# A change to a kernel

A Trainium2 kernel in Tile. Each change is traced through the code before it is run; then its result is given, and at the end why.

## The inputs

From the reference program:

~~~python
D_MODEL = 1024
BATCH = 1
SEQ = 512
DEPTH = 1
PLE_DIM = 256
D_POOL = 512
POOL_WINDOWS = (2, 4, 8, 16)
N_POOL_GROUPS = len(POOL_WINDOWS)
POOL_GROUP = D_POOL // N_POOL_GROUPS
D_ATTN = D_MODEL - D_POOL
N_HEADS = 8
HEAD_DIM = D_ATTN // N_HEADS
MOBA_BLOCK = 256
MOBA_TOPK = 3
Q_CHUNK = 32
NUM_BUCKETS = 32
MAX_DISTANCE = 128
D_FF = 2816
CONV_WIDTH = 3
EPS = 1e-6
D_IN = D_POOL + 3 * D_ATTN
kernel_name = "hybrid_pool_moba_convffn_block"
_drawn_inputs = setup_inputs
def setup_inputs(seed: int = 0) -> dict:
    key = jax.random.key(seed)
    ks = jax.random.split(key, 20)
    f32 = jnp.float32
    nrm = lambda k, shape, s: jax.random.normal(k, shape, f32) * s
    gain = lambda k: 1.0 + nrm(k, (DEPTH, D_MODEL), 0.05)
    return {
        "x": nrm(ks[0], (BATCH, SEQ, D_MODEL), 1.0),
        "p": nrm(ks[1], (DEPTH, BATCH, SEQ, PLE_DIM), 1.0),
        "rel_bias": nrm(ks[2], (NUM_BUCKETS, N_HEADS), 0.5),
        "g_mix_pre": gain(ks[3]),
        "g_mix_post": gain(ks[4]),
        "g_ffn_pre": gain(ks[5]),
        "g_ffn_post": gain(ks[6]),
        "w_in": nrm(ks[7], (DEPTH, D_MODEL, D_IN), D_MODEL ** -0.5),
        "w_pool": nrm(ks[8], (DEPTH, N_POOL_GROUPS, POOL_GROUP, POOL_GROUP), POOL_GROUP ** -0.5),
        "pool_scale": 1.0 + nrm(ks[9], (DEPTH, D_POOL), 0.1),
        "w_out": nrm(ks[10], (DEPTH, D_MODEL, D_MODEL), D_MODEL ** -0.5),
        "w_up": nrm(ks[11], (DEPTH, D_MODEL, 2 * D_FF), D_MODEL ** -0.5),
        "conv_w": nrm(ks[12], (DEPTH, CONV_WIDTH, D_FF), CONV_WIDTH ** -0.5),
        "conv_b": nrm(ks[13], (DEPTH, D_FF), 0.02),
        "w_down": nrm(ks[14], (DEPTH, D_FF, D_MODEL), D_FF ** -0.5),
        "w_ple": nrm(ks[15], (DEPTH, PLE_DIM, D_MODEL), PLE_DIM ** -0.5),
        "w_ple_gate": nrm(ks[16], (DEPTH, D_MODEL, D_MODEL), D_MODEL ** -0.5),
    }
def setup_inputs(seed=0):
    import zlib
    import numpy as np
    out = dict(_drawn_inputs(seed))
    spreads = {}
    factors = {'conv_b': 5.198}
    for name, (base, spread) in spreads.items():
        noise = np.random.default_rng([zlib.crc32(name.encode()), seed]).standard_normal(out[name].shape)
        drawn = base * np.exp(spread * noise) if base else spread * noise
        out[name] = __import__('jax').numpy.asarray(drawn.astype(out[name].dtype))
    for name, factor in factors.items():
        out[name] = (out[name] * factor).astype(out[name].dtype)
    return out
~~~

## The kernel

This version passes the check below.

~~~python
import math
from contextlib import ExitStack
import numpy as np
import concourse.bass as bass
import concourse.tile as tile
from concourse import mybir
from concourse._compat import with_exitstack
from concourse.masks import make_identity
F32 = mybir.dt.float32
F32R = mybir.dt.float32r
AF = mybir.ActivationFunctionType
ALU = mybir.AluOpType
PSUM = bass.MemoryType.PSUM
DRAM = bass.MemoryType.DRAM
P = 128
S = 512
D = 1024
NT = S // P
KD = D // P
PLE = 256
H = 8
DH = 64
FF = 2816
NF = FF // P
EPS = 1e-6
VW = 640
MASKED = 3.0e38
GELU_C = math.sqrt(2.0 / math.pi)
GELU_A = 0.044715
NK = NF // 2
_PAIRS = [range(k, min(k + 2, NK)) for k in range(0, NK, 2)]
def _staggered(lead, trail, lag):
    n = len(_PAIRS)
    return [(i, _PAIRS[j - d]) for j in range(n + lag) for d, ps in ((0, lead), (lag, trail)) if 0 <= j - d < n
            for i in ps]
GROUPS = _staggered((1, 5), (2,), 1) + _staggered((3, 6), (), 0) + _staggered((4,), (7,), 2)
class _Weights:
    RAW, PAIRS = 2, 6
    def __init__(self, nc, pool):
        self.nc, self.pool = nc, pool
        self.chunks, self.raw, self.pairs = [], {}, {}
        self.loaded = self.split = self.used = 0
    def cols(self, w, col):
        self.chunks.append(([w[:, col:col + 256].rearrange("(k p) c -> p k c", p=P)], 2))
    def rows(self, w, k0, n, col, width):
        src = w[k0 * P:(k0 + n) * P, col:col + width]
        self.chunks.append(([src.rearrange("(k p) c -> p k c", p=P)], 1))
    def blocks(self, *srcs):
        self.chunks.append((srcs, 0))
    def load(self, between=None):
        c = self.loaded
        srcs, axis = self.chunks[c]
        raw = self.pool.tile([P, 2048], F32, tag="raw", name=f"raw{c}", bufs=self.RAW)
        if axis == 0:
            self.raw[c] = raw.rearrange("p (s a b) -> p s a b", s=2, a=2)
            for s, src in enumerate(srcs):
                self.nc.sync.dma_start(self.raw[c][:, s, :src.shape[1], :], src)
        else:
            src = srcs[0]
            self.raw[c] = raw.rearrange("p (a b) -> p a b", a=src.shape[1])
            n = 2 if c < 2 else 1
            step = src.shape[1] // n
            for i in range(n):
                part = slice(i * step, (i + 1) * step)
                self.nc.sync.dma_start(self.raw[c][:, part, :], src[:, part, :])
                if between is not None:
                    between(i)
        self.loaded += 1
    def ahead(self, n):
        while self.split < min(self.used + n, 2 * len(self.chunks)):
            c, s = divmod(self.split, 2)
            while self.loaded <= c:
                self.load()
            raw, (srcs, axis) = self.raw[c], self.chunks[c]
            if axis == 0:
                view = raw[:, s, :srcs[s].shape[1], :]
            else:
                half = raw.shape[axis] // 2
                part = slice(s * half, (s + 1) * half)
                view = raw[:, part, :] if axis == 1 else raw[:, :, part]
            pair = []
            for kind in "hl":
                t = self.pool.tile([P, 1024], F32R, tag="w" + kind, name=f"w{kind}{self.split}", bufs=self.PAIRS)
                size = view.shape[1] * view.shape[2]
                pair.append(t[:, :size].rearrange("p (a b) -> p a b", a=view.shape[1]))
            self.nc.scalar.copy(pair[0], view)
            self.nc.vector.tensor_sub(pair[1], view, pair[0].bitcast(F32))
            self.pairs[self.split] = pair
            self.split += 1
            if s == 1:
                del self.raw[c]
                while self.loaded < min(c + 1 + self.RAW, len(self.chunks)):
                    self.load()
    def take(self):
        self.ahead(1)
        self.used += 1
        return self.pairs.pop(self.used - 1)
@with_exitstack
def hybrid_layer(ctx, tc, x, p, rel_bias, g_mix_pre, g_mix_post, g_ffn_pre, g_ffn_post, w_in, w_pool,
                 pool_scale, w_out, w_up, conv_w, conv_b, w_down, w_ple, w_ple_gate, onehot, out):
    nc = tc.nc
    act, dve, pool, pe, sp = nc.scalar, nc.vector, nc.gpsimd, nc.tensor, nc.sync
    const = ctx.enter_context(tc.tile_pool(name="const", bufs=1))
    small = ctx.enter_context(tc.tile_pool(name="small", bufs=6))
    keep = ctx.enter_context(tc.tile_pool(name="keep", bufs=1))
    wts = ctx.enter_context(tc.tile_pool(name="wts", bufs=1))
    psum = ctx.enter_context(tc.tile_pool(name="psum", bufs=1, space=PSUM))
    dram = ctx.enter_context(tc.tile_pool(name="dram", bufs=1, space=DRAM))
    banks = {"mm": 2, "s": 3, "pt": 3}
    def bank(name, tag="mm"):
        return psum.tile([P, 512], F32, tag=tag, name=name, bufs=banks[tag])
    W = _Weights(nc, wts)
    for k0 in (0, 4):
        W.rows(w_in, k0, 4, 1536, 512)
    W.cols(w_in, 512)
    W.cols(w_in, 1024)
    W.cols(w_in, 0)
    W.cols(w_in, 768)
    W.cols(w_in, 1280)
    W.cols(w_in, 256)
    for n in range(2):
        for k0 in (0, 4):
            W.rows(w_out, k0, 4, 512 * n, 512)
    for fb in range(NF // 2):
        W.cols(w_up, 256 * fb)
        W.cols(w_up, FF + 256 * fb)
    tsum = dram.tile([P, NK, 4, 512], F32, name="tsum")
    def down_block(i, ks):
        place = {5: 1, 6: 3, 7: 0, 4: 2}
        if i in place:
            return tsum[:, ks[0]:ks[-1] + 1, place[i], :]
        row, n = {1: (0, 0), 2: (NK, 0), 3: (NK, 1)}[i]
        src = w_down[(row + ks[0]) * P:(row + ks[-1] + 1) * P, n * 512:(n + 1) * 512]
        return src.rearrange("(k p) c -> p k c", p=P)
    for g in range(0, len(GROUPS), 2):
        W.blocks(*(down_block(*group) for group in GROUPS[g:g + 2]))
    W.rows(w_ple, 0, 2, 0, D)
    for n in range(2):
        for k0 in (0, 4):
            W.rows(w_ple_gate, k0, 4, 512 * n, 512)
    def mm3(o, st, mv, first, last, more=False):
        pe.matmul(o, st[1], mv[0], start=first, stop=False, skip_group_check=more)
        pe.matmul(o, st[0], mv[1], start=False, stop=False, skip_group_check=more)
        pe.matmul(o, st[0], mv[0], start=False, stop=last, skip_group_check=more)
    def split(pair, src):
        act.copy(pair[0], src)
        dve.tensor_sub(pair[1], src, pair[0].bitcast(F32))
    ident = const.tile([P, P], F32, name="ident")
    make_identity(nc, ident)
    cols = const.tile([P, 4 * NF + 4], F32, name="cols")
    cw = cols[:, :4 * NF].rearrange("p (w f) -> p w f", w=4)
    pscale = cols[:, 4 * NF:]
    mhalf = const.tile([P, 1], F32, name="mhalf")
    pool.memset(mhalf, -0.5)
    def gains(pl, g, name):
        t = pl.tile([P, D], F32, name=name)
        pool.dma_start(t, bass.AP(tensor=g.tensor, offset=g.offset, ap=[[0, P], [1, D]]))
        return t
    def mean_square(src, junk, name):
        ms = small.tile([P, 1], F32, tag="ms", name=name)
        act.activation(junk, src, AF.Square, scale=D ** -0.5, accum_out=ms)
        return ms
    def rstd_of(ms, name, add=EPS):
        r = small.tile([P, 1], F32, tag="rstd", name=name)
        pool.tensor_scalar(r, ms, add, None, op0=ALU.add)
        pool.tensor_tensor(out=r, in0=r, in1=mhalf, op=ALU.pow)
        return r
    hT = [keep.tile([P, NT, KD, P], F32R, tag=f"hT{i}", name=f"hT{i}") for i in range(2)]
    def put_transposed(t, src, tag):
        for c in range(2):
            ps = bank(f"tr{t}_{c}", tag)
            for k in range(4):
                pe.transpose(ps[:, k * P:(k + 1) * P], src[:, (4 * c + k) * P:(4 * c + k + 1) * P], ident)
            split([q[:, t, 4 * c:4 * c + 4] for q in hT], ps.rearrange("p (k q) -> p k q", k=4))
    def h_moving(k, half=None):
        part = slice(0, NT) if half is None else slice(2 * half, 2 * half + 2)
        return [q[:, part, k, :] for q in hT]
    def h_stationary(t, k):
        return [q[:, t, k, :] for q in hT]
    def token_product(o, t, subs, ks, first, last, st):
        for k in ks:
            mm3(o, st(t, k), [q[:, k % 2, :] for q in subs[k // 2]], first and k == ks[0], last and k == ks[-1])
    ph1 = ExitStack()
    yt_pool = ph1.enter_context(tc.tile_pool(name="yt", bufs=1, side="right"))
    yT = [yt_pool.tile([P, KD, S], F32R, name=f"yT{i}") for i in range(2)]
    at = ExitStack()
    ap_ = at.enter_context(tc.tile_pool(name="attn", bufs=1, reuse_waits="tile"))
    V = ap_.tile([P, NT, H // 2, 2, 2, DH], F32R, name="V")
    T = ap_.tile([P, H, S], F32, name="T")
    early_ctx = ExitStack()
    early = early_ctx.enter_context(tc.tile_pool(name="early", bufs=1))
    ones = early.tile([1, P], F32, name="ones")
    pool.memset(ones, 1.0)
    g_row = early.tile([1, D], F32, name="g_row")
    xs = [early.tile([P, D], F32, name=f"xa{t}") for t in range(NT)]
    def load_x(t):
        sp.dma_start(xs[t], x[t * P:(t + 1) * P, :])
    sp.dma_start(g_row, bass.AP(tensor=g_mix_pre.tensor, offset=g_mix_pre.offset, ap=[[0, 1], [1, D]]))
    load_x(0)
    W.load(lambda i: load_x(1) if i == 1 else None)
    W.load(lambda i: load_x(2) if i == 1 else None)
    load_x(3)
    oh = early.tile([32, VW], F32, name="oh")
    pool.dma_start(oh, onehot)
    rb = early.tile([32, H], F32, name="rb")
    pool.dma_start(rb, rel_bias)
    W.load()
    rows = early.tile([4 * NF + 4, P], F32, name="rows")
    sp.dma_start(rows[:3 * NF], conv_w.rearrange("w (f p) -> (w f) p", p=P))
    sp.dma_start(rows[3 * NF:4 * NF], conv_b.rearrange("(f p) -> f p", p=P))
    sp.dma_start(rows[4 * NF:], pool_scale.rearrange("(g p) -> g p", p=P))
    idle = bank("idle", "mm")
    def busy(n):
        for _ in range(n):
            pe.transpose(idle[:, :P], ident, ident)
    busy(8)
    g_ps = [bank(f"g_pre{c}", "s") for c in range(2)]
    for c in range(2):
        pe.matmul(g_ps[c], ones, g_row[:, c * 512:(c + 1) * 512], start=True, stop=True)
    busy(5)
    hn = {}
    def first_norm(t):
        hn[t] = early.tile([P, D], F32, tag="hn", name=f"hn{t}", bufs=2)
        r = rstd_of(mean_square(xs[t], hn[t], f"msx{t}"), f"rx{t}")
        for c in range(2):
            part = slice(c * 512, (c + 1) * 512)
            dve.scalar_tensor_tensor(hn[t][:, part], xs[t][:, part], r, g_ps[c], op0=ALU.mult, op1=ALU.mult)
    vps = {}
    def keep_values(t):
        v = vps[t].rearrange("p (g e d) -> p g e d", e=2, d=DH)
        for e in range(2):
            split((V[:, t, :, e, e, :], V[:, t, :, e, 1 - e, :]), v[:, :, e, :])
    def value_part(t, ks, first, last):
        if first:
            vps[t] = bank(f"v{t}")
        token_product(vps[t], t, vsub, ks, first, last, h_stationary)
    vsub = []
    first_norm(0)
    W.ahead(1)
    put_transposed(0, hn[0], "pt")
    vb = early.tile([H, VW], F32, name="vb")
    vb_ps = [bank("vb0", "s"), bank("vb1", "pt")]
    for c in range(2):
        pe.matmul(vb_ps[c][:H, :VW // 2], rb, oh[:, c * VW // 2:(c + 1) * VW // 2], start=True, stop=True)
    W.ahead(2)
    first_norm(1)
    vsub += [W.take() for _ in range(2)]
    value_part(0, range(4), True, False)
    vsub += [W.take() for _ in range(2)]
    first_norm(2)
    put_transposed(1, hn[1], "pt")
    for c in range(2):
        act.mul(vb[:, c * VW // 2:(c + 1) * VW // 2], vb_ps[c][:H, :VW // 2], -1.0)
    pool.memset(vb[:, S:], MASKED)
    value_part(0, range(4, KD), False, True)
    first_norm(3)
    put_transposed(2, hn[2], "pt")
    keep_values(0)
    value_part(1, range(KD), True, True)
    line = dram.tile([H, VW], F32, name="line")
    sp.dma_start(line, vb)
    scr = dram.tile([H, P, VW], F32, name="scr")
    pool.dma_start(scr, line[:, None, :].to_broadcast([H, P, VW]))
    put_transposed(3, hn[3], "pt")
    ps = bank("rows", "pt")
    pe.transpose(ps[:, :4 * NF + 4], rows, ident[:4 * NF + 4, :4 * NF + 4])
    act.copy(cols, ps[:, :4 * NF + 4])
    W.ahead(2)
    keep_values(1)
    value_part(2, range(KD), True, True)
    keep_values(2)
    value_part(3, range(KD), True, True)
    keep_values(3)
    early_ctx.close()
    ap2 = at.enter_context(tc.tile_pool(name="attn2", bufs=1, reuse_waits="tile"))
    wpool = ap2.tile([P, S], F32, tag="d", name="wpool", bufs=1).rearrange("p (g d) -> p g d", g=4)
    sp.dma_start(wpool, w_pool.rearrange("g c d -> c g d"))
    wp = [ap2.tile([P, 4, P], F32R, name=f"wp{i}") for i in range(2)]
    inv_count = ap2.tile([P, 16], F32, name="inv_count")
    pool.iota(inv_count, pattern=[[1, 16]], base=1, channel_multiplier=0, allow_small_or_imprecise_dtypes=True)
    dve.reciprocal(inv_count, inv_count)
    ub = [ap2.tile([P, 16 + S], F32, name=f"u{i}") for i in range(3)]
    for u in ub:
        pool.memset(u[:, :16], 0.0)
    def project(name, tag="mm", n=3):
        w = W.take()
        ps = bank(name, tag)
        for k in range(KD):
            mm3(ps, [q[:, k, :] for q in w], h_moving(k), k == 0, k == KD - 1)
        W.ahead(n)
        return ps
    qT, kT, L = {}, {}, {}
    def query(hp):
        ps = project(f"q{hp}")
        hi, lo = qT[hp] = [ap2.tile([P, S], F32R, tag=f"q{c}", name=f"q{c}{hp}", bufs=2) for c in "hl"]
        act.mul(hi, ps, -(DH ** -0.5))
        dve.scalar_tensor_tensor(lo, ps, -(DH ** -0.5), hi.bitcast(F32), op0=ALU.mult, op1=ALU.subtract)
    def key(hp):
        ps = project(f"k{hp}")
        kT[hp] = [ap2.tile([P, S], F32R, tag=f"k{c}", name=f"k{c}{hp}", bufs=2) for c in "hl"]
        split(kT[hp], ps)
    place = {3: (0, 0, 768), 2: (1, 0, 384), 0: (1, 384, 0), 1: (2, 0, 128)}
    def scores(h):
        hp, e = divmod(h, 2)
        rows = slice(e * DH, (e + 1) * DH)
        bk = [bank(f"s{h}_{b}", "s") for b in range(3)]
        for i, (b, c, _) in place.items():
            n = (i + 1) * P
            mm3(bk[b][:, c:c + n], [q[rows, i * P:n] for q in qT[hp]], [q[rows, :n] for q in kT[hp]], True, True)
        L[h] = ap2.tile([P, 1280], F32, tag="L", name=f"L{h}", bufs=1)
        m = small.tile([P, 12], F32, tag="m", name=f"m{h}", bufs=2)
        for i, (b, c, o) in place.items():
            n = (i + 1) * P
            l = L[h][:, o:o + n]
            dve.tensor_tensor_reduce(out=l, in0=bk[b][:, c:c + n], in1=T[:, h, S - n:], scale=1.0, scalar=MASKED,
                                     op0=ALU.add, op1=ALU.min, accum_out=m[:, i:i + 1])
            act.activation(l, l, AF.Exp, bias=m[:, i:i + 1], scale=-1.0, accum_out=m[:, 4 + i:5 + i])
        dve.reciprocal(m[:, 8:], m[:, 4:8])
        for i, (b, c, o) in place.items():
            l = L[h][:, o:o + (i + 1) * P]
            dve.tensor_scalar_mul(l, l, m[:, 8 + i:9 + i])
    PT = [ap2.tile([P, 1408], F32R, name=f"PT{i}") for i in range(2)]
    pool.memset(ub[0], 0.0)
    for q in PT:
        act.copy(q[:, :P], ub[0][:, :P])
    groups = (((0, 0), (0, 1), (0, 2), (0, 3)), ((1, 1), (1, 2), (1, 3)), ((2, 2), (2, 3), (3, 3)))
    def transposes(h):
        at_ = P
        for b, blocks in enumerate(groups):
            ps = bank(f"pt{h}_{b}", "pt")
            for c, (j, i) in enumerate(blocks):
                o = place[i][2] + j * P
                pe.transpose(ps[:, c * P:(c + 1) * P], L[h][:, o:o + P], ident)
            n = len(blocks) * P
            split([q[:, at_:at_ + n] for q in PT], ps[:, :n])
            at_ += n
    def moving(q, j):
        if j < 3:
            o = (P, P + 512, P + 896)[j]
            return q[:, o:o + (NT - j) * P]
        return q.rearrange("p (a b) -> p a b", b=P)[:, 0::10, :]
    def values(h):
        hp, e = divmod(h, 2)
        ps = bank(f"o{h}", "pt")
        for j in range(NT):
            o = ps[:, min(j, 2) * P:]
            if j == 3:
                o = o.rearrange("p (a b) -> p a b", b=P)
            w = V[:, j, hp, e].rearrange("p a d -> p (a d)")
            for c in (1, 0):
                pe.matmul(o, w, moving(PT[c], j), start=j == 0 and c == 1, stop=j == NT - 1 and c == 0)
        rows = slice(e * DH, (e + 1) * DH)
        other = slice((1 - e) * DH, (2 - e) * DH)
        hi, lo = (q[rows, 4 + hp, :] for q in yT)
        t = ap2.tile([P, S], F32, tag="t", name=f"t{h}", bufs=1)
        act.copy(t[rows, :], ps[other, :])
        act.copy(hi, ps[rows, :])
        d = ap2.tile([P, S], F32, tag="d", name=f"d{h}", bufs=1)
        dve.tensor_sub(d[rows, :], ps[rows, :], hi.bitcast(F32))
        dve.tensor_add(lo, d[rows, :], t[rows, :])
    pooled = {}
    def pool_in(g):
        w = 2 << g
        ps = project(f"u{g}", n=4 if g == 3 else 3)
        act.copy(ub[0][:, 16:], ps)
        src = ub[0]
        for lvl in range(g + 1):
            nxt = ub[1 + lvl % 2]
            pool.tensor_tensor(out=nxt[:, 16:], in0=src[:, 16:], in1=src[:, 16 - (1 << lvl):16 + S - (1 << lvl)],
                               op=ALU.add)
            src = nxt
        pool.tensor_tensor(out=src[:, 16:16 + w], in0=src[:, 16:16 + w], in1=inv_count[:, :w], op=ALU.mult)
        pool.tensor_scalar(src[:, 16 + w:], src[:, 16 + w:], 1.0 / w, None, op0=ALU.mult)
        pooled[g] = ap2.tile([P, S], F32, tag="pd", name=f"pd{g}", bufs=2)
        pool.tensor_tensor(out=pooled[g], in0=src[:, 16:], in1=ub[0][:, 16:], op=ALU.subtract)
    def pool_mid(g):
        src = pooled[g]
        pooled[g] = [ap2.tile([P, S], F32R, tag=f"p{i}", name=f"p{i}_{g}", bufs=1) for i in range(2)]
        split(pooled[g], src)
    def pool_out(g, tag="mm"):
        mp = bank(f"mix{g}", tag)
        mm3(mp, [q[:, g, :] for q in wp], pooled[g], True, True)
        act.mul(yT[0][:, g, :], mp, pscale[:, g:g + 1])
        dve.scalar_tensor_tensor(yT[1][:, g, :], mp, pscale[:, g:g + 1], yT[0][:, g, :].bitcast(F32),
                                 op0=ALU.mult, op1=ALU.subtract)
    pool.dma_start(T, bass.AP(tensor=scr.tensor, offset=scr.offset + 127, ap=[[VW - 1, P], [P * VW, H], [1, S]]))
    def y_stationary(t, k):
        return [q[:, k, t * P:(t + 1) * P] for q in yT]
    yb = {}
    part = (4, 5, 0, 1, 6)
    query(0)
    query(1)
    key(0)
    key(1)
    split(wp, wpool)
    scores(0)
    fills = {0: [lambda: pool_in(0)], 1: [lambda: pool_in(1)],
             2: [lambda: query(2), lambda: pool_out(0)],
             3: [lambda: query(3), lambda: key(2), lambda: pool_out(1)],
             4: [lambda: key(3)], 5: [lambda: pool_in(2)],
             6: [lambda: pool_in(3)]}
    after = {1: lambda: pool_mid(0), 2: lambda: pool_mid(1), 6: lambda: pool_mid(2)}
    for h in range(H - 1):
        for f in fills[h]:
            f()
        transposes(h)
        scores(h + 1)
        values(h)
        if h in after:
            after[h]()
    wo = []
    def out_part(t, n, ks, first, last):
        if first:
            yb[t, n] = bank(f"y{t}_{n}", "mm" if t < 2 else "s")
        token_product(yb[t, n], t, wo, ks, first, last, y_stationary)
    wo = [W.take() for _ in range(4)]
    out_part(0, 0, part, True, False)
    transposes(H - 1)
    out_part(1, 0, part, True, False)
    pool_out(2, "pt")
    values(H - 1)
    pool_mid(3)
    out_part(2, 0, part, True, False)
    pool_out(3, "pt")
    out_part(3, 0, part, True, False)
    at.close()
    res = ctx.enter_context(tc.tile_pool(name="res", bufs=1, reuse_waits="tile"))
    op_ = ph1.enter_context(tc.tile_pool(name="outp", bufs=1, side="right", reuse_waits="tile"))
    g_post = gains(op_, g_mix_post, "g_mix_post")
    g_pre = gains(op_, g_ffn_pre, "g_ffn_pre")
    X = [op_.tile([P, D], F32, name=f"x{t}") for t in range(NT)]
    xd = dram.tile([NT, P, D], F32, name="xd")
    for t in range(NT):
        pool.dma_start(X[t], x[t * P:(t + 1) * P, :])
    pT = [res.tile([P, 2, S], F32R, name=f"pT{i}") for i in range(2)]
    pin = op_.tile([P, NT, PLE], F32, name="pin")
    pool.dma_start(pin, p.rearrange("(t q) c -> q t c", q=P))
    ya = [op_.tile([P, D], F32, tag="ya", name=f"ya{t}", bufs=4) for t in range(NT)]
    s0 = []
    for t in range(NT):
        out_part(t, 0, (2, 3, 7), False, True)
        if t == NT - 1:
            wo = [W.take() for _ in range(4)]
            W.ahead(1)
        junk = op_.tile([P, D], F32, tag="hn", name=f"junk{t}", bufs=2)
        ms = mean_square(yb[t, 0], junk[:, :512], f"msy{t}_0")
        s = op_.tile([P, 1], F32, tag="s0", name=f"s0_{t}", bufs=NT)
        pool.tensor_scalar(s, ms, EPS, None, op0=ALU.add)
        s0.append(s)
        dve.tensor_mul(ya[t][:, :512], yb[t, 0], g_post[:, :512])
        if t < NT - 1:
            W.ahead(2)
    def second_norm(t, n=0):
        hn = op_.tile([P, D], F32, tag="hn", name=f"h2n{t}", bufs=2)
        ms = mean_square(yb[t, 1], hn[:, :512], f"msy{t}_1")
        dve.tensor_mul(ya[t][:, 512:], yb[t, 1], g_post[:, 512:])
        r = rstd_of(ms, f"ry{t}", s0[t])
        dve.scalar_tensor_tensor(X[t], ya[t], r, X[t], op0=ALU.mult, op1=ALU.add)
        if t:
            put_transposed(t - 1, h2[t - 1], "pt")
        ms = mean_square(X[t], hn, f"msh{t}")
        dve.tensor_mul(ya[t], X[t], g_pre)
        r = rstd_of(ms, f"rh{t}")
        W.ahead(n)
        dve.tensor_scalar_mul(hn, ya[t], r)
        h2.append(hn)
    h2 = []
    low, high = range(4), range(4, KD)
    first = []
    def up_half(i, half):
        w, ps = first[i]
        for k in range(KD):
            mm3(ps[:, half * 256:(half + 1) * 256], [q[:, k, :] for q in w], h_moving(k, half), k == 0, k == KD - 1)
    def up_part(i):
        first.append((W.take(), bank(f"up{i}", "mm" if i < 2 else "s")))
        up_half(i, 0)
    out_part(0, 1, range(KD), True, True)
    for k in range(2):
        ps = bank(f"trp{k}", "pt")
        for t in range(NT):
            pe.transpose(ps[:, t * P:(t + 1) * P], pin[:, t, k * P:(k + 1) * P], ident)
        split([q[:, k, :] for q in pT], ps)
    W.ahead(2)
    second_norm(0)
    out_part(1, 1, range(KD), True, True)
    out_part(2, 1, low, True, False)
    second_norm(1)
    out_part(2, 1, high, False, True)
    out_part(3, 1, low, True, False)
    second_norm(2)
    out_part(3, 1, high, False, True)
    W.ahead(3)
    up_part(0)
    second_norm(3, 3)
    for t in range(NT):
        pool.dma_start(xd[t], X[t])
    up_part(1)
    up_part(2)
    put_transposed(3, h2[3], "pt")
    W.ahead(2)
    up_part(3)
    c_ = {}
    def gate_post(f, pg):
        c0 = cp.tile([P, S], F32, tag="c0", name=f"c0_{f}", bufs=3)
        act.activation(c0, pg, AF.Identity, bias=cw[:, 3, f:f + 1], scale=cw[:, 2, f:f + 1])
        dve.scalar_tensor_tensor(c0[:, 1:], pg[:, :S - 1], cw[:, 1, f:f + 1], c0[:, 1:], op0=ALU.mult, op1=ALU.add)
        dve.scalar_tensor_tensor(c0[:, 2:], pg[:, :S - 2], cw[:, 0, f:f + 1], c0[:, 2:], op0=ALU.mult, op1=ALU.add)
        c_[f] = c0
        return lambda: gelu(f)
    def gelu(f):
        c0 = c_[f]
        sq = cp.tile([P, S], F32, tag="sq", name=f"sq_{f}")
        act.square(sq, c0)
        dve.scalar_tensor_tensor(sq, sq, 1 / GELU_A, c0, op0=ALU.add, op1=ALU.mult)
        act.activation(sq, sq, AF.Tanh, scale=GELU_A * GELU_C)
        dve.scalar_tensor_tensor(c0, sq, 1.0, c0, op0=ALU.add, op1=ALU.mult)
    def value_post(f, pv):
        dve.scalar_tensor_tensor(M[:, f, :], c_.pop(f), 0.5, pv, op0=ALU.mult, op1=ALU.mult)
        if f >= NK:
            token_sums(f)
    ph1.close()
    late = ExitStack()
    lp = late.enter_context(tc.tile_pool(name="late", bufs=1, reuse_waits="tile"))
    M = lp.tile([P, NF, S], F32, name="M")
    dn_ctx = ExitStack()
    S1, S2 = (lp.tile([P, NK, 2 * P], F32, name=f"S{i}") for i in (1, 2))
    def tokens01(f, n=1):
        return M[:, f:f + n, :2 * P]
    def tokens23(f, n=1):
        return M[:, f:f + n, 2 * P:]
    def token_sums(f):
        k = f - NK
        s1, s2 = S1[:, k:k + 1, :], S2[:, k:k + 1, :]
        pool.tensor_tensor(out=s1, in0=tokens23(k), in1=tokens23(f), op=ALU.add)
        pool.tensor_tensor(out=tokens23(k), in0=tokens01(k), in1=tokens23(k), op=ALU.subtract)
        pool.tensor_tensor(out=s2, in0=s1, in1=tokens01(k), op=ALU.subtract)
    tw_ctx = ExitStack()
    tw = tw_ctx.enter_context(tc.tile_pool(name="tw", bufs=2, reuse_waits="tile"))
    b_ = []
    def weight_load():
        k = len(b_)
        if k < NK:
            b = tw.tile([P, 4, 512], F32, tag="b", name=f"b{k}")
            for i, row in enumerate((k, NK + k)):
                src = w_down[row * P:(row + 1) * P, :].rearrange("p (n c) -> p n c", n=2)
                pool.dma_start(b[:, 2 * i:2 * i + 2, :], src)
            b_.append(b)
    def weight_sums(k):
        weight_load()
        b = b_[k]
        for o, i0, i1 in ((1, 1, 0), (3, 3, 1), (0, 3, 0), (2, 2, 3)):
            pool.tensor_tensor(out=b[:, o, :], in0=b[:, i0, :], in1=b[:, i1, :], op=ALU.subtract)
        pool.dma_start(tsum[:, k, :, :], b)
    weight_load()
    cp_ctx = ExitStack()
    cp = cp_ctx.enter_context(tc.tile_pool(name="conv", bufs=2, side="right", reuse_waits="tile"))
    rest = lambda: None
    for i, (post, f) in enumerate(((gate_post, 0), (gate_post, 1), (value_post, 0), (value_post, 1))):
        up_half(i, 1)
        W.ahead(min(3 + i, 5))
        more = post(f, first[i][1])
        rest()
        rest = more or (lambda: None)
    m_ = []
    def m_next():
        if len(m_) == len(GROUPS):
            return
        i, ks = GROUPS[len(m_)]
        k, n = ks[0], len(ks)
        src = {1: tokens01(k, n), 5: S1[:, k:k + n, :], 2: tokens01(NK + k, n), 3: tokens01(NK + k, n),
               6: S2[:, k:k + n, :], 4: tokens23(NK + k, n), 7: tokens23(k, n)}[i]
        pair = [mp.tile([P, 2, 2 * P], F32R, tag=f"m{c}", name=f"m{c}{len(m_)}")[:, :n, :] for c in "hl"]
        split(pair, src)
        if i == 2:
            dve.tensor_sub(src, src, S2[:, k:k + n, :])
        m_.append(pair)
    tags = ("mm", "s", "mm", "s", "s")
    u = 0
    for fb in range(1, NF // 2):
        for post in (gate_post, value_post):
            for f in (2 * fb, 2 * fb + 1):
                ps = project(f"{post.__name__[:4]}{f}", tags[u % 5])
                rest()
                rest = post(f, ps) or (lambda: None)
                if u % 2 == 0 and u // 2 < NK:
                    weight_sums(u // 2)
                u += 1
                if u == 36:
                    tw_ctx.close()
                    mp = late.enter_context(tc.tile_pool(name="m", bufs=3, reuse_waits="tile"))
                if u in (38, 39):
                    m_next()
    cp_ctx.close()
    dp = dn_ctx.enter_context(tc.tile_pool(name="down", bufs=1, side="right", reuse_waits="tile"))
    g_post = gains(dp, g_ffn_post, "g_ffn_post")
    z_ = [dp.tile([P, D], F32, name=f"z{t}") for t in range(NT)]
    X = [s_.rearrange("p k q -> p (k q)")[:, a * D:(a + 1) * D] for s_ in (S1, S2) for a in range(2)]
    def third_norm(t, junk):
        r = rstd_of(mean_square(z_[t], junk, f"msd{t}"), f"rd{t}")
        yield
        dve.tensor_mul(z_[t], z_[t], g_post)
        yield
        dve.scalar_tensor_tensor(X[t], z_[t], r, X[t], op0=ALU.mult, op1=ALU.add)
        yield
    def steps(gens):
        for g in gens:
            yield from g
    acc = {}
    for i, tg in ((1, ("pt", "pt")), (5, ("pt", "mm")), (2, ("s", "mm")), (4, ("s", "s"))):
        acc[i] = [bank(f"d{i}_{a}", tg[a]) for a in range(2)]
    acc[6] = acc[7] = acc[1]
    acc[3] = acc[5]
    todo = iter(())
    for g, (i, ks) in enumerate(GROUPS):
        m_next()
        w = W.take()
        m = m_[g]
        for e, k in enumerate(ks):
            for a in range(2):
                mm3(acc[i][a], [q[:, e, a * P:(a + 1) * P] for q in m], [q[:, e, :] for q in w],
                    k == 0 and i in (1, 5, 2, 4), k == NK - 1, i in (3, 6, 7))
        if ks[-1] == NK - 1:
            for a in range(2):
                if i == 1:
                    (act.copy if a else dve.tensor_copy)(z_[a][:, :512], acc[1][a])
                elif i == 5:
                    (act.copy if a else dve.tensor_copy)(z_[2 + a][:, 512:], acc[5][a])
                elif i == 2:
                    dve.tensor_add(z_[a][:, :512], z_[a][:, :512], acc[2][a])
                    sp.dma_start(X[a], xd[a])
                elif i == 6:
                    part = z_[a][:, 512:]
                    act.copy(part, acc[3][a])
                    dve.tensor_add(part, part, acc[1][a])
                    sp.dma_start(X[2 + a], xd[2 + a])
                    if a:
                        todo = steps([third_norm(t, M[:, 2 * t:2 * t + 2, :]) for t in range(2)])
        W.ahead(4)
        if i == 7:
            next(todo, None)
    for _ in todo:
        pass
    for t in range(2, NT):
        act.copy(z_[t][:, :512], acc[4][t - 2])
        dve.tensor_add(z_[t][:, 512:], z_[t][:, 512:], acc[1][t - 2])
        dve.tensor_add(z_[t][:, :512], z_[t][:, :512], acc[1][t - 2])
    E = M[:, :2 * NT, :].rearrange("p (t n) q -> p t (n q)", n=2)
    turn = iter(range(2 * NT, 18))
    def gate_out(t, c0, width, ps):
        cols = slice(c0, c0 + width)
        sg = M[:, next(turn), :width]
        act.activation(sg, ps, AF.Sigmoid)
        dve.tensor_mul(sg, sg, E[:, t, cols])
        dve.tensor_add(sg, sg, X[t][:, cols])
        sp.dma_start(out[t * P:(t + 1) * P, cols], sg)
    we = [W.take() for _ in range(2)]
    hT[:] = [keep.tile([P, NT, KD, P], F32R, tag=f"hT{i}", name=f"xT{i}") for i in range(2)]
    tags = iter(("mm", "mm", "s") * 4)
    def embedding(t, n):
        ps = bank(f"e{t}_{n}", next(tags))
        for k in range(2):
            mm3(ps, [q[:, k, t * P:(t + 1) * P] for q in pT], [q[:, 0, n * 512:(n + 1) * 512] for q in we[k]],
                k == 0, k == 1)
        act.copy(E[:, t, n * 512:(n + 1) * 512], ps)
    def gate_part(t, n, c, width):
        ps = bank(f"g{t}_{n}_{c}")
        sub = [[q[:, :, c:c + width] for q in w] for w in wq]
        token_product(ps[:, c:c + width], t, sub, range(KD), True, True, h_stationary)
        gate_out(t, n * 512 + c, width, ps[:, c:c + width])
    todo = third_norm(2, M[:, 18:20, :])
    for t in range(NT):
        for n in range(2):
            embedding(t, n)
            next(todo, None)
        if t < 2:
            put_transposed(t, X[t], "pt" if t else "s")
        if t == 1:
            W.ahead(2)
            todo = third_norm(3, M[:, 20:22, :])
    put_transposed(2, X[2], "pt")
    wq = [W.take() for _ in range(4)]
    for t in range(NT):
        gate_part(t, 0, 0, 512)
        if t == 0:
            put_transposed(3, X[3], "s")
        W.ahead((0, 1, 2, 4)[t])
    wq = [W.take() for _ in range(4)]
    for t in range(NT - 1):
        gate_part(t, 1, 0, 512)
    for c in range(0, 512, 256):
        gate_part(NT - 1, 1, c, 256)
    late.close()
    dn_ctx.close()
def _bias_onehot():
    n = np.arange(S - 1, -1, -1)
    nf = np.maximum(n, 1).astype(np.float32)
    large = 16 + (np.log(nf / np.float32(16)) / np.float32(math.log(8.0)) * np.float32(16)).astype(np.int32)
    bucket = np.where(n < 16, n, np.minimum(large, 31))
    oh = np.zeros((32, VW), np.float32)
    oh[bucket, np.arange(S)] = 1.0
    return oh
_INS = ["x", "p", "rel_bias", "g_mix_pre", "g_mix_post", "g_ffn_pre", "g_ffn_post", "w_in", "w_pool",
        "pool_scale", "w_out", "w_up", "conv_w", "conv_b", "w_down", "w_ple", "w_ple_gate"]
_LEAD = {"x": 1, "p": 2, "rel_bias": 0}
def kernel(**inputs):
    import concourse.bacc as bacc
    from concourse.bass_utils import run_bass_kernel_spmd
    nc = bacc.Bacc("TRN2", target_bir_lowering=False, num_devices=1, dynamic_dma_scratch_size=4096)
    arrays, args = {}, []
    def add(name, a):
        arrays[f"in_{name}"] = a
        args.append(nc.dram_tensor(f"in_{name}", a.shape, mybir.dt.from_np(a.dtype), kind="ExternalInput").ap())
    for name in _INS:
        a = np.ascontiguousarray(inputs[name])
        add(name, a.reshape(a.shape[_LEAD.get(name, 1):]))
    add("onehot", _bias_onehot())
    out = nc.dram_tensor("out", (S, D), F32, kind="ExternalOutput").ap()
    with tile.TileContext(nc) as tc:
        with tc.manual_schedule():
            hybrid_layer(tc, *args, out)
    r = run_bass_kernel_spmd(nc, [arrays], core_ids=[0])
    return r.results[0]["out"].reshape(1, S, D)
~~~

## The check

Each version is built for the chip and then run in the instruction-level simulator with its race detector on. The run must end, and the outputs must be finite and agree with the reference within bounds. A version can fail by a data race, a semaphore race, a deadlock, NaN or inf, wrong values, a read of memory that it has not written, or a refusal by the build. The simulator fills memory that was never written with NaN and refuses most reads of bytes that still belong to an earlier tile. Tile gives a tile its slot at its first write; tiles of one tag take their slots in the order in which the code first writes them, while other ready work may be reordered; a deadlock over slots is found when the kernel is built.

## Change 1, to the kernel above

~~~diff
--- before.py
+++ after.py
@@ -34,6 +34,8 @@
     return [(i, _PAIRS[j - d]) for j in range(n + lag) for d, ps in ((0, lead), (lag, trail)) if 0 <= j - d < n
             for i in ps]
 GROUPS = _staggered((1, 5), (2,), 1) + _staggered((3, 6), (), 0) + _staggered((4,), (7,), 2)
+KG = KD // 2
+GATE = (1, 2, 5, 6, 3, 7, 4)
 class _Weights:
     RAW, PAIRS = 2, 6
     def __init__(self, nc, pool):
@@ -47,9 +49,14 @@
         self.chunks.append(([src.rearrange("(k p) c -> p k c", p=P)], 1))
     def blocks(self, *srcs):
         self.chunks.append((srcs, 0))
+    def pairs_of(self, *srcs):
+        self.chunks.append((srcs, None))
     def load(self, between=None):
         c = self.loaded
         srcs, axis = self.chunks[c]
+        self.loaded += 1
+        if axis is None:
+            return
         raw = self.pool.tile([P, 2048], F32, tag="raw", name=f"raw{c}", bufs=self.RAW)
         if axis == 0:
             self.raw[c] = raw.rearrange("p (s a b) -> p s a b", s=2, a=2)
@@ -65,16 +72,18 @@
                 self.nc.sync.dma_start(self.raw[c][:, part, :], src[:, part, :])
                 if between is not None:
                     between(i)
-        self.loaded += 1
     def ahead(self, n):
         while self.split < min(self.used + n, 2 * len(self.chunks)):
             c, s = divmod(self.split, 2)
             while self.loaded <= c:
                 self.load()
-            raw, (srcs, axis) = self.raw[c], self.chunks[c]
-            if axis == 0:
-                view = raw[:, s, :srcs[s].shape[1], :]
+            srcs, axis = self.chunks[c]
+            if axis is None:
+                view = srcs[s][0]
+            elif axis == 0:
+                view = self.raw[c][:, s, :srcs[s].shape[1], :]
             else:
+                raw = self.raw[c]
                 half = raw.shape[axis] // 2
                 part = slice(s * half, (s + 1) * half)
                 view = raw[:, part, :] if axis == 1 else raw[:, :, part]
@@ -83,12 +92,16 @@
                 t = self.pool.tile([P, 1024], F32R, tag="w" + kind, name=f"w{kind}{self.split}", bufs=self.PAIRS)
                 size = view.shape[1] * view.shape[2]
                 pair.append(t[:, :size].rearrange("p (a b) -> p a b", a=view.shape[1]))
-            self.nc.scalar.copy(pair[0], view)
-            self.nc.vector.tensor_sub(pair[1], view, pair[0].bitcast(F32))
+            if axis is None:
+                for t, src in zip(pair, srcs[s]):
+                    self.nc.sync.dma_start(t.bitcast(F32), src)
+            else:
+                self.nc.scalar.copy(pair[0], view)
+                self.nc.vector.tensor_sub(pair[1], view, pair[0].bitcast(F32))
             self.pairs[self.split] = pair
             self.split += 1
             if s == 1:
-                del self.raw[c]
+                self.raw.pop(c, None)
                 while self.loaded < min(c + 1 + self.RAW, len(self.chunks)):
                     self.load()
     def take(self):
@@ -135,9 +148,16 @@
     for g in range(0, len(GROUPS), 2):
         W.blocks(*(down_block(*group) for group in GROUPS[g:g + 2]))
     W.rows(w_ple, 0, 2, 0, D)
-    for n in range(2):
-        for k0 in (0, 4):
-            W.rows(w_ple_gate, k0, 4, 512 * n, 512)
+    gsum = dram.tile([4, P, 2, KG, 512], F32, name="gsum")
+    def gate_sum(i):
+        place = {7: 0, 5: 1, 4: 2, 6: 3}[i]
+        return [[gsum[place, :, c, k0:k0 + 2, :] for c in range(2)] for k0 in (0, 2)]
+    for i in GATE:
+        if i in (1, 2, 3):
+            row, n = {1: (0, 0), 2: (KG, 0), 3: (KG, 1)}[i]
+            W.rows(w_ple_gate, row, KG, 512 * n, 512)
+        else:
+            W.pairs_of(*gate_sum(i))
     def mm3(o, st, mv, first, last, more=False):
         pe.matmul(o, st[1], mv[0], start=first, stop=False, skip_group_check=more)
         pe.matmul(o, st[0], mv[1], start=False, stop=False, skip_group_check=more)
@@ -515,19 +535,22 @@
         act.activation(sq, sq, AF.Tanh, scale=GELU_A * GELU_C)
         dve.scalar_tensor_tensor(c0, sq, 1.0, c0, op0=ALU.add, op1=ALU.mult)
     def value_post(f, pv):
-        dve.scalar_tensor_tensor(M[:, f, :], c_.pop(f), 0.5, pv, op0=ALU.mult, op1=ALU.mult)
+        dve.scalar_tensor_tensor(M(f)[:, 0, :], c_.pop(f), 0.5, pv, op0=ALU.mult, op1=ALU.mult)
         if f >= NK:
             token_sums(f)
     ph1.close()
     late = ExitStack()
     lp = late.enter_context(tc.tile_pool(name="late", bufs=1, reuse_waits="tile"))
-    M = lp.tile([P, NF, S], F32, name="M")
+    N_LOW = 15
+    m_low, m_high = (lp.tile([P, n, S], F32, tag=f"M{i}", name=f"M{i}") for i, n in enumerate((N_LOW, NF - N_LOW)))
+    def M(f, n=1):
+        return m_low[:, f:f + n, :] if f + n <= N_LOW else m_high[:, f - N_LOW:f + n - N_LOW, :]
     dn_ctx = ExitStack()
     S1, S2 = (lp.tile([P, NK, 2 * P], F32, name=f"S{i}") for i in (1, 2))
     def tokens01(f, n=1):
-        return M[:, f:f + n, :2 * P]
+        return M(f, n)[:, :, :2 * P]
     def tokens23(f, n=1):
-        return M[:, f:f + n, 2 * P:]
+        return M(f, n)[:, :, 2 * P:]
     def token_sums(f):
         k = f - NK
         s1, s2 = S1[:, k:k + 1, :], S2[:, k:k + 1, :]
@@ -539,18 +562,28 @@
     b_ = []
     def weight_load():
         k = len(b_)
-        if k < NK:
-            b = tw.tile([P, 4, 512], F32, tag="b", name=f"b{k}")
-            for i, row in enumerate((k, NK + k)):
-                src = w_down[row * P:(row + 1) * P, :].rearrange("p (n c) -> p n c", n=2)
+        if k < NK + KG:
+            w, k, half = (w_down, k, NK) if k < NK else (w_ple_gate, k - NK, KG)
+            b = tw.tile([P, 4, 512], F32, tag="b", name=f"b{len(b_)}")
+            for i, row in enumerate((k, half + k)):
+                src = w[row * P:(row + 1) * P, :].rearrange("p (n c) -> p n c", n=2)
                 pool.dma_start(b[:, 2 * i:2 * i + 2, :], src)
             b_.append(b)
     def weight_sums(k):
-        weight_load()
-        b = b_[k]
-        for o, i0, i1 in ((1, 1, 0), (3, 3, 1), (0, 3, 0), (2, 2, 3)):
-            pool.tensor_tensor(out=b[:, o, :], in0=b[:, i0, :], in1=b[:, i1, :], op=ALU.subtract)
-        pool.dma_start(tsum[:, k, :, :], b)
+        if k < NK + KG:
+            weight_load()
+            b = b_[k]
+            for o, i0, i1 in ((1, 1, 0), (3, 3, 1), (0, 3, 0), (2, 2, 3)):
+                pool.tensor_tensor(out=b[:, o, :], in0=b[:, i0, :], in1=b[:, i1, :], op=ALU.subtract)
+            if k < NK:
+                pool.dma_start(tsum[:, k, :, :], b)
+    def split_sums(k, half):
+        part = slice(2 * half, 2 * half + 2)
+        pair = [tw.tile([P, 2, 512], F32R, tag=f"b{c}", name=f"b{c}{k}_{half}", bufs=1) for c in "hl"]
+        split(pair, b_[k][:, part, :])
+        for c in range(2):
+            dst = gsum[part, :, c, k - NK, :].rearrange("b p c -> p b c")
+            pool.dma_start(dst, pair[c].bitcast(F32))
     weight_load()
     cp_ctx = ExitStack()
     cp = cp_ctx.enter_context(tc.tile_pool(name="conv", bufs=2, side="right", reuse_waits="tile"))
@@ -582,8 +615,15 @@
                 ps = project(f"{post.__name__[:4]}{f}", tags[u % 5])
                 rest()
                 rest = post(f, ps) or (lambda: None)
-                if u % 2 == 0 and u // 2 < NK:
-                    weight_sums(u // 2)
+                if u < 2 * NK:
+                    if u % 2 == 0:
+                        weight_sums(u // 2)
+                elif u < 2 * NK + 3 * KG + 1:
+                    k, step = divmod(u - 2 * NK, 3)
+                    if step != 1 and u > 2 * NK:
+                        split_sums(NK + k - (step == 0), int(step == 0))
+                    if step == 0:
+                        weight_sums(NK + k)
                 u += 1
                 if u == 36:
                     tw_ctx.close()
@@ -634,7 +674,7 @@
                     dve.tensor_add(part, part, acc[1][a])
                     sp.dma_start(X[2 + a], xd[2 + a])
                     if a:
-                        todo = steps([third_norm(t, M[:, 2 * t:2 * t + 2, :]) for t in range(2)])
+                        todo = steps([third_norm(t, M(2 * t, 2)) for t in range(2)])
         W.ahead(4)
         if i == 7:
             next(todo, None)
@@ -644,51 +684,133 @@
         act.copy(z_[t][:, :512], acc[4][t - 2])
         dve.tensor_add(z_[t][:, 512:], z_[t][:, 512:], acc[1][t - 2])
         dve.tensor_add(z_[t][:, :512], z_[t][:, :512], acc[1][t - 2])
-    E = M[:, :2 * NT, :].rearrange("p (t n) q -> p t (n q)", n=2)
-    turn = iter(range(2 * NT, 18))
-    def gate_out(t, c0, width, ps):
-        cols = slice(c0, c0 + width)
-        sg = M[:, next(turn), :width]
-        act.activation(sg, ps, AF.Sigmoid)
-        dve.tensor_mul(sg, sg, E[:, t, cols])
-        dve.tensor_add(sg, sg, X[t][:, cols])
-        sp.dma_start(out[t * P:(t + 1) * P, cols], sg)
+    S24 = lp.tile([P, NF - N_LOW, S], F32R, tag="M1", name="S24")
+    E = m_low[:, :2 * NT, :].rearrange("p (t n) q -> p t (n q)", n=2)
+    def rows_of(i, a):
+        return m_low[:, 2 * NT + i + a, :]
+    held = {1: 0, 6: 2, 5: 4, 4: 0}
+    A11, A12 = ([z_[a][:, c * 512:(c + 1) * 512] for a in range(2)] for c in range(2))
+    A21, A22 = ([z_[2 + a][:, c * 512:(c + 1) * 512] for a in range(2)] for c in range(2))
+    def gate_out(t, n, src, sg, c0=0, width=512):
+        here, cols = slice(c0, c0 + width), slice(n * 512 + c0, n * 512 + c0 + width)
+        act.activation(sg[:, here], src[:, here], AF.Sigmoid)
+        dve.tensor_mul(sg[:, here], sg[:, here], E[:, t, cols])
+        dve.tensor_add(sg[:, here], sg[:, here], X[t][:, cols])
+        sp.dma_start(out[t * P:(t + 1) * P, cols], sg[:, here])
     we = [W.take() for _ in range(2)]
     hT[:] = [keep.tile([P, NT, KD, P], F32R, tag=f"hT{i}", name=f"xT{i}") for i in range(2)]
-    tags = iter(("mm", "mm", "s") * 4)
     def embedding(t, n):
-        ps = bank(f"e{t}_{n}", next(tags))
+        ps = bank(f"e{t}_{n}")
         for k in range(2):
             mm3(ps, [q[:, k, t * P:(t + 1) * P] for q in pT], [q[:, 0, n * 512:(n + 1) * 512] for q in we[k]],
                 k == 0, k == 1)
         act.copy(E[:, t, n * 512:(n + 1) * 512], ps)
-    def gate_part(t, n, c, width):
-        ps = bank(f"g{t}_{n}_{c}")
-        sub = [[q[:, :, c:c + width] for q in w] for w in wq]
-        token_product(ps[:, c:c + width], t, sub, range(KD), True, True, h_stationary)
-        gate_out(t, n * 512 + c, width, ps[:, c:c + width])
-    todo = third_norm(2, M[:, 18:20, :])
-    for t in range(NT):
+    def x_transposed(t, c, tag):
+        ps = bank(f"tr{t}_{c}", tag)
+        for k in range(4):
+            pe.transpose(ps[:, k * P:(k + 1) * P], X[t][:, (4 * c + k) * P:(4 * c + k + 1) * P], ident)
+        return ps
+    def by_tiles(ap):
+        return ap.rearrange("p (k q) -> p k q", k=KG)
+    def first_half(t):
+        for c, raw in enumerate((A11, A12)):
+            ps = x_transposed(t, c, "s")
+            split([q[:, t, KG * c:KG * (c + 1)] for q in hT], by_tiles(ps))
+            act.copy(raw[t], ps)
+    s_ = {}
+    def second_half(a):
+        t = 2 + a
+        ps = x_transposed(t, 0, "s")
+        act.copy(A21[a], ps)
+        ps = x_transposed(t, 1, "pt" if a else "s")
+        split([q[:, t, KG:] for q in hT], by_tiles(ps))
+        dve.tensor_add(A22[a], ps, A21[a])
+        pool.tensor_tensor(out=A21[a], in0=A11[a], in1=A21[a], op=ALU.subtract)
+        pool.tensor_tensor(out=A11[a], in0=A22[a], in1=A11[a], op=ALU.subtract)
+        pool.tensor_tensor(out=A12[a], in0=A12[a], in1=A11[a], op=ALU.subtract)
+        split([q[:, t, :KG] for q in hT], by_tiles(A22[a]))
+    def split_sum(i, a):
+        src = {6: A11, 3: A12, 7: A21}[i][a]
+        if i == 6 or (i, a) == (3, 0):
+            s_[i, a] = [S24[:, {6: 0, 3: 4}[i] + 2 * a + c, :] for c in range(2)]
+        else:
+            s_[i, a] = [mp.tile([P, 2, 2 * P], F32R, tag=f"m{c}", name=f"s{i}{c}{a}").rearrange("p a b -> p (a b)")
+                        for c in "hl"]
+        split(s_[i, a], src)
+    def operand(i, a, k):
+        if i in (6, 3, 7):
+            return [q[:, k * P:(k + 1) * P] for q in s_[i, a]]
+        t, k0 = {1: (0, 0), 2: (0, KG), 4: (2, KG), 5: (2, 0)}[i]
+        return [q[:, t + a, k0 + k, :] for q in hT]
+    acc = {}
+    def product(i, a, c0=0, width=512):
+        cols = slice(c0, c0 + width)
+        for k in range(KG):
+            mm3(acc[i][a][:, cols], operand(i, a, k), [q[:, k % 2, cols] for q in wq[k // 2]],
+                k == 0 and i in (1, 2, 5), k == KG - 1, i not in (1, 2, 5))
+    def keep_sum(i, a):
+        act.copy(rows_of(held[i], a), acc[i][a])
+    def add_sum(i, j, a):
+        o = rows_of(held[i], a)
+        dve.tensor_add(o, o, acc[j][a])
+        return o
+    for t in range(2):
         for n in range(2):
             embedding(t, n)
-            next(todo, None)
-        if t < 2:
-            put_transposed(t, X[t], "pt" if t else "s")
-        if t == 1:
-            W.ahead(2)
-            todo = third_norm(3, M[:, 20:22, :])
-    put_transposed(2, X[2], "pt")
-    wq = [W.take() for _ in range(4)]
-    for t in range(NT):
-        gate_part(t, 0, 0, 512)
-        if t == 0:
-            put_transposed(3, X[3], "s")
-        W.ahead((0, 1, 2, 4)[t])
-    wq = [W.take() for _ in range(4)]
-    for t in range(NT - 1):
-        gate_part(t, 1, 0, 512)
+        first_half(t)
+    wq = [W.take() for _ in range(2)]
+    acc[1] = acc[6] = acc[7] = acc[4] = [bank(f"g1_{a}", "pt") for a in range(2)]
+    for a in range(2):
+        product(1, a)
+    W.ahead(2)
+    for _ in steps([third_norm(t, m_low[:, 2 * t:2 * t + 2, :]) for t in (2, 3)]):
+        pass
+    for a in range(2):
+        keep_sum(1, a)
+    for t in range(2, NT):
+        for n in range(2):
+            embedding(t, n)
+    W.ahead(4)
+    for a in range(2):
+        second_half(a)
+    wq = [W.take() for _ in range(2)]
+    W.ahead(4)
+    acc[2] = [bank(f"g2_{a}") for a in range(2)]
+    for a in range(2):
+        product(2, a)
+        gate_out(a, 0, add_sum(1, 2, a), rows_of(held[1], a))
+        split_sum(6, a)
+    wq = [W.take() for _ in range(2)]
+    W.ahead(4)
+    acc[5] = acc[3] = [bank(f"g5_{a}", "s") for a in range(2)]
+    for a in range(2):
+        product(5, a)
+        keep_sum(5, a)
+        split_sum(3, a)
+    wq = [W.take() for _ in range(2)]
+    W.ahead(4)
+    for a in range(2):
+        product(6, a)
+        keep_sum(6, a)
+        split_sum(7, a)
+    wq = [W.take() for _ in range(2)]
+    W.ahead(4)
+    for a in range(2):
+        product(3, a)
+        gate_out(a, 1, add_sum(6, 3, a), rows_of(held[6], a))
+    wq = [W.take() for _ in range(2)]
+    W.ahead(4)
+    for a in range(2):
+        product(7, a)
+        add_sum(5, 7, a)
+    wq = [W.take() for _ in range(2)]
+    product(4, 0)
+    for a in range(2):
+        gate_out(2 + a, 1, rows_of(held[5], a), rows_of(held[5], a))
+    gate_out(2, 0, acc[4][0], rows_of(held[4], 0))
     for c in range(0, 512, 256):
-        gate_part(NT - 1, 1, c, 256)
+        product(4, 1, c, 256)
+        gate_out(3, 0, acc[4][1], rows_of(held[4], 1), c, 256)
     late.close()
     dn_ctx.close()
 def _bias_onehot():
~~~

### Trace

1. The diff in order.
- `KG = 4` and `GATE` set the new order of gate products.
- `_Weights` gains `pairs_of` (axis `None`). `load` counts first and returns without a raw tile for `None`. `ahead` fills `wh`/`wl` by DMA for those chunks.
- `gsum` is a new DRAM tile [4, P, 2, 4, 512]; the gate chunks become seven.
- `M` becomes `m_low` (15 rows, tag `M0`) and `m_high` (7 rows, tag `M1`) behind a function.
- `weight_load`, `weight_sums` and the new `split_sums` (tags `bh`, `bl`, bufs 1, in `tw`) also handle `w_ple_gate`. The up loop schedules them.
- The tail becomes seven block products: `S24` on tag `M1`, operands in `z_`, PSUM banks `pt`/`mm`/`s`, results in `m_low` rows 8 to 13.

2. Does any `M(f, n)` straddle row 15? Two-row calls have k = 0, 2, 4, 6, 8. `NK + k` gives 11, 13, 15, 17, 19, and 21 with n = 1. 13 + 2 = 15 satisfies `f + n <= N_LOW`; 15 goes to `m_high[0:2]` and 21 to `m_high[6:7]`. For k up to 10 all stay low. No straddle.

3. Up loop: u runs 0 to 39.
- u = 0, 2, …, 20 call `weight_sums(0..10)`, and the last loads b11.
- u = 22: k = 0, step 0, `weight_sums(11)`, loading b12.
- u = 24: `split_sums(11, 0)`.
- u = 25: `split_sums(11, 1)`, then `weight_sums(12)`, loading b13 into b11's slot, whose last readers are already emitted.
- u = 33: `split_sums(14, 0)`.
- u = 34: `split_sums(14, 1)`; `weight_sums(15)` fails `k < NK + KG`.

`tw_ctx.close()` follows u = 35, so no use of `tw` comes after it. With bufs 1, the second `bh` waits for the DMA out of the first. Pool issues that DMA after ACT and DVE finish the earlier split, all earlier in the code, so no cycle forms.

4. Are all `gsum` bytes written under the names that are read? `dst = gsum[part, :, c, k - NK, :]` becomes [P, 2, 512], with parts 0..1 and 2..3, c = 0, 1 and k − NK = 0..3. That covers everything. The reads `gsum[place, :, c, k0:k0 + 2, :]` are [P, 2, 512] each. `gsum` is a Tile DRAM tile, so its write-to-read dependencies are tracked. Both DMAs see F32 on both sides through `bitcast(F32)`, so nothing casts. The Trainium skill's DMA page makes casting GpSimd-only and says a float32r destination always casts; the bitcast avoids that on `nc.sync`. The stored bits came from F32R outputs, so the matmul reads already rounded values.

5. Algebra. With b = (B11, B12, B21, B22), the four subtractions give b1 = B12−B11 = T1, b3 = B22−T1 = T2, b0 = B22−B12 = T3, b2 = B21−T2. Places 7:0, 5:1, 4:2, 6:3 match T3, T1, −T4, T2. In `second_half`, A22 becomes S1 = A21+A22, A21 becomes S3 = A11−A21, A11 becomes S2 = S1−A11, A12 becomes S4 = A12−S2. `operand` uses S2, S4, S3 for 6, 3, 7; `hT[2+a, :4]` = S1 for 5 and `hT[2+a, 4:]` = A22 for 4.

Sums: C11 = P1+P2; row 10+a holds P1+P6 and receives P5+P3, giving C12; row 12+a holds P5 and receives P1+P6+P7, giving C22; `acc[4]` ends as P1+P6+P7 plus the negated product, which is C21. Each `gate_out` names the matching token block and column half.

6. PSUM accumulation. Only products 1, 2, 5 use `start` at k = 0; 6, 7, 4 continue P1's bank and 3 continues P5's. The Trainium skill's PSUM page says a matmul without `first_mm` adds where the bit is set, and reads leave bits alone. P1 and P5 wrote all 512 columns of all 128 partitions, and each acc tile owns its bank. `product(4, 1, c, 256)` also never starts, so the second half's bits survive. Tile serializes the SIGMOID read of columns 0..255 against matmuls into 256..511 of that bank.

7. Bank counts. `pt` has three: g1_0, g1_1 and `tr3_1`. `mm` rotates the embeddings, then holds g2. `s` rotates transposes, then holds two g5 banks. Every earlier holder's last read precedes the next first write.

8. Does `S24` meet live `m_high` data? Its first write is `split_sum(6, 0)`, after all `m_next` reads. Both are 7×512×4 = 14,336 bytes. Indices are 0..3 for i = 6 and 4, 5 for (3, 0); row 6 is unread. The other split sums need three `m` tiles per tag, and bufs is 3.

9. `z_` reuse: `first_half` writes z0 and z1 after `third_norm(0, 1)` is drained. z2 and z3 are overwritten only after `third_norm(2, 3)` has made X. Junk rows 4..7 are used before `embedding` fills them. Rows 8..13 lie within 15.

10. Weight slots, six per kind. At each `ahead(4)` the newest pair is used+3, so its slot held pair used−3 or earlier. Unemitted products use only used−1 and used−2. So an SP DMA waiting for a slot waits only on emitted matmuls, whose loads preceded it on SP. Gate takes: 7 × 2 = 14, equal to 7 chunks × 2. Raw tiles g1, g2, g3 rotate through two slots after their splits. `self.raw.pop(c, None)` handles chunks without raw.

11. Space: `tw` grows by 2 × 4 KiB. Up phase: keep 32, wts 64, res 8, late 66, tw 24, conv 10, which is 204 KiB plus about 1.5 KiB for const and small. That is within 5 KiB of 208, so in bytes: 208,896 + about 1,500 = about 210,400, under about 212,800. The kernel also asks for only 4096 of DMA scratch, and the untouched attention phase totals about 215 KiB, so room remains.

12. Operand legality: new Pool operations touch only `z_`, `b`, `bh` and `bl` in SBUF. `dve.tensor_add(A22[a], ps, A21[a])` has one PSUM input, and so does each split.

13. Nothing followed above reaches a failure. The riskiest access is the F32 DMA into `wh`/`wl` from `gsum`; `split(pair, b_[k][:, part, :])` before the store and the tracked DRAM tile close it. A builder rule about how F32R operands are produced is not something the Trainium skill states. The forecast is a pass.

Verdict before the run: it passes the check (chance of passing: 80 in 100).

### Result

The version passed the check. It also gave the right result on a Trainium2 chip.

## Why change 1 passed

A near version deadlocked:

~~~text
DeadlockException: Deadlock detected!
Tile b13_3054 (needed by I-3055, InstDMACopy from kernel.py::567) is waiting for a slot of tag 'b' of pool 'tw' (bufs=2); all of that tag's slots are held by b11_2893, b12_2979.
Tile raw30_3140 (needed by I-3141, InstDMACopy from kernel.py::72) is waiting for a slot of tag 'raw' of pool 'wts' (bufs=2); all of that tag's slots are held by raw28_2968, raw29_3048.
Tile bh11_1_3105 (needed by I-3107, InstTensorCopy from kernel.py::166) is waiting for a slot of tag 'bh' of pool 'tw' (bufs=1); all of that tag's slots are held by bh11_0_3061.
If the tiles on a line above must be live at the same time, raise bufs= for their tag or give some of them another tag.
[cut]
~~~

From that version to this one (the hunks that bear on the fault; 11 others are left out):

~~~diff
--- before.py
+++ after.py
@@ -613,8 +616,13 @@
                 rest()
                 rest = post(f, ps) or (lambda: None)
-                if u % 2 == 0:
-                    weight_sums(u // 2)
-                if NK + 1 <= u // 2 <= NK + KG:
-                    split_sums(u // 2 - 1, u % 2)
+                if u < 2 * NK:
+                    if u % 2 == 0:
+                        weight_sums(u // 2)
+                elif u < 2 * NK + 3 * KG + 1:
+                    k, step = divmod(u - 2 * NK, 3)
+                    if step != 1 and u > 2 * NK:
+                        split_sums(NK + k - (step == 0), int(step == 0))
+                    if step == 0:
+                        weight_sums(NK + k)
                 u += 1
                 if u == 36:
~~~

The likeliest place to break was the rotation of tag `b` (bufs=2) with `bh`/`bl` (bufs=1) in the up loop. `split_sums` still reads `b_[k]` after `weight_sums(k)`, and `weight_sums(k + 1)` loads `b_[k + 2]` into that tile's slot.

Here u = 24 runs `split_sums(11, 0)`. At u = 25, `split_sums(11, 1)` comes first and only then `weight_sums(12)`, which loads b13. The same order repeats at u = 28, where b14 takes b12's slot. The line `split_sums(NK + k - (step == 0), int(step == 0))`, placed before `weight_sums(NK + k)`, keeps it right.

In the near version, u = 24 called `weight_sums(12)` before either split of b11. Its message names b13 waiting on b11 and b12, and bh11_1 waiting on bh11_0. The DMA for b13 is issued from Pool and needs b11 released. b11's last reader is the second split, which needs bh11_0's slot, and bh11_0's store is also issued from Pool, behind b13's DMA. That closes the cycle. raw30 is likely a consequence: its load waits on splits stuck behind bh11_1's copy.

The rule comes from the message and the code's order: a slot is reused only after the old tile's last reader, so that reader must not depend on work queued behind the reuse.

The trace in hindsight. Step 3 decided it: it ran u = 24 and 25 and found b13 loaded "into b11's slot, whose last readers are already emitted", with the bufs=1 `bh` wait closed as well.

Step 12 is false in "and so does each split". The splits in `split_sums` (from `b_[k]`) and in `split_sum` (from `A11`, `A12`, `A21`) have no PSUM input, nor has the one from `A22`. One PSUM input is the most any split has, so they remain legal.

Step 13 left open how the builder treats F32R operands filled by DMA. The pass in the simulator and the right result on the chip settle that for these lines.

To carry over. When a change adds later readers to a rotating tile whose next load goes out on the same queue as the stores those readers feed, run the loop by hand and check that every read of the old tile is emitted before the load that takes its slot.
